# A change to a kernel

A Trainium2 kernel in Tile. Each change is traced through the code before it is run; then its result is given, and at the end why.

## The inputs

From the reference program:

~~~python
D_MODEL = 1024
BATCH = 1
SEQ = 256
DEPTH = 1
ATTN_HEADS = 8
HEAD_DIM = D_MODEL // 16
ATTN_WIDTH = ATTN_HEADS * HEAD_DIM
ROPE_DIM = HEAD_DIM // 4
ROPE_THETA = 500000.0
MOBA_BLOCK = 256
MOBA_TOP_K = 3
QUERY_CHUNK = 64
POOL_WINDOWS = (2, 4, 8, 16)
POOL_GROUPS = len(POOL_WINDOWS)
POOL_WIDTH = D_MODEL // 2
POOL_GROUP_DIM = POOL_WIDTH // POOL_GROUPS
N_BRANCHES = 2
IN_WIDTH = 3 * ATTN_WIDTH + POOL_WIDTH + N_BRANCHES * D_MODEL
D_FF = 2816
CONV_WIDTH = 3
EPS = 1e-6
NEG_INF = -1e30
DEPTH_2 = 2
MLA_HEADS = 8
MLA_NOPE = 64
MLA_ROPE = 32
MLA_V = 64
Q_LORA = 384
KV_LORA = 256
ROPE_BASE = 10000.0
DSA_HEADS = 8
DSA_DIM = 64
IDX_HEADS = 8
IDX_DIM = 32
TOPK_MAX = 256
D_MIX = MLA_HEADS * MLA_V + DSA_HEADS * DSA_DIM
N_EXPERTS = 16
N_GROUPS = 4
EXPERTS_PER_GROUP = N_EXPERTS // N_GROUPS
TOP_K_EXPERTS = 2
GROUP_SCORE_K = 2
D_FF_EXPERT = 512
ALPHA = (2.0 * DEPTH_2) ** 0.25
BETA = (8.0 * DEPTH_2) ** -0.25
Q_BLOCK = 128
LN_EPS = 1e-5
RMS_EPS = 1e-6
def setup_inputs(seed=0):
    out = dict(first_inputs(seed))
    for name, value in second_inputs(seed + 1).items():
        if name != "x":
            out[name + "_2"] = value
    return out
def setup_inputs(seed=0):
    import zlib
    import numpy as np
    out = dict(_drawn_inputs(seed))
    spreads = {}
    factors = {'norm_mix_g': 3.395,
     'q_norm_g': 8.0,
     'k_norm_g': 8.0,
     'norm_ffn_g': 2.992,
     'conv_b': 3.099,
     'q_norm_g_2': 8.0,
     'kv_norm_g_2': 8.0,
     'router_bias_2': 4.12}
    for name, (base, spread) in spreads.items():
        noise = np.random.default_rng([zlib.crc32(name.encode()), seed]).standard_normal(out[name].shape)
        drawn = base * np.exp(spread * noise) if base else spread * noise
        out[name] = __import__('jax').numpy.asarray(drawn.astype(out[name].dtype))
    for name, factor in factors.items():
        out[name] = (out[name] * factor).astype(out[name].dtype)
    return out
~~~

## The kernel

This version passes the check below. Parts that the changes do not touch are left out, as marked.

~~~python
from contextlib import ExitStack
import ml_dtypes
import numpy as np
import concourse.bass as bass
import concourse.tile as tile
from concourse import mybir
from concourse.masks import make_identity
F32 = mybir.dt.float32
F32R = mybir.dt.float32r
BF16 = mybir.dt.bfloat16
I32 = mybir.dt.int32
AF = mybir.ActivationFunctionType
ALU = mybir.AluOpType
AX = mybir.AxisListType
PSUM = bass.MemoryType.PSUM
T = 256
D = 1024
KD = D // 128
DFF = 2816
NF = DFF // 128
WINDOWS = (2, 4, 8, 16)
EPS = 1e-6
NEG = -1e30
ALPHA = 4.0 ** 0.25
RING = 56 * 1024
SPAN = ((0, 128), (128, 256))
def body(tc, a, out, dbg=None, upto=None):
    nc = tc.nc
    te, ve, se, ge, sy = nc.tensor, nc.vector, nc.scalar, nc.gpsimd, nc.sync
    ctx = ExitStack()
    const = ctx.enter_context(tc.tile_pool(name="const", bufs=1))
    wp = ctx.enter_context(tc.tile_pool(name="wp", bufs=1))
    psum = ctx.enter_context(tc.tile_pool(name="psum", bufs=1, space=PSUM))
    ring = wp.ring(RING, name="ring")
    def A(name, shape=(128, 512)):
        return psum.tile(list(shape), F32, tag="A", name=name, bufs=4)
    def H(name, shape=(128, 2, 512)):
        return psum.tile(list(shape), F32, tag="H", name=name, bufs=2)
    def act(name, dt=F32, shape=(128, KD, T)):
        return wp.tile(list(shape), dt, tag="act", name=name, bufs=10)
    def hl8(name, dt=F32R, shape=(128, 2, 1024)):
        return wp.tile(list(shape), dt, tag="hl", name=name, bufs=5)
    def pp8(name, dt=F32, shape=(128, 2, 1024)):
        return wp.tile(list(shape), dt, tag="pp", name=name, bufs=2)
    def t2(name, shape=(128, 384), dt=F32):
        return wp.tile(list(shape), dt, tag="t2", name=name, bufs=4)
    def t1(name, shape=(128, T), dt=F32):
        return wp.tile(list(shape), dt, tag="t1", name=name, bufs=2)
    def pin(i):
        return tc.keep_in_program_order(i)
    def mm(o, l, r, start, stop):
        return te.matmul(o, lhsT=l, rhs=r, start=start, stop=stop, skip_group_check=True)
    def mm3(o, wh, wl, xh, xl, start, stop):
        mm(o, wh, xh, start, False)
        mm(o, wh, xl, False, False)
        return mm(o, wl, xh, False, stop)
    def transposed(o, x, start):
        te.matmul(o, lhsT=x, rhs=ident, is_transpose=True, start=start, stop=False, skip_group_check=True)
    def lo_of(dst, src, hi, eng=None):
        return (eng or ve).tensor_tensor(out=dst, in0=src, in1=hi.bitcast(F32), op=ALU.subtract)
    def split(raw, shape=(1024,), eng=None, tile_=hl8, scale=1.0):
        t = tile_("hl", F32R, (128, 2, 1024))
        n = int(np.prod(shape))
        hi, lo = (t[:, i, 0:n] for i in range(2))
        if len(shape) == 2:
            hi, lo = (v.rearrange("p (a b) -> p a b", b=shape[1]) for v in (hi, lo))
        if raw is not None:
            se.activation(hi, raw, AF.Copy, scale=scale)
            HI["lo"] = lo_of(lo, raw, hi, eng)
        return hi, lo
    HI = {}
    def keep_warm(n, dst):
        for _ in range(n):
            te.transpose(dst, ident, ident)
    behind = const.tile([128, 3], F32, name="behind")
    def after(i, col):
        ve.tensor_scalar(behind[:, i:i + 1], col, 1.0, 1.0, op0=ALU.max, op1=ALU.min)
    def table(func, col):
        se.activation(warm[:, 1:2], col, func, scale=0.0, bias=epsc[0:1, 0:1])
    epsc = const.tile([128, 2], F32, name="epsc")
    ve.memset(epsc[:, 0:1], EPS)
    ve.memset(epsc[:, 1:2], 1e-5 / ALPHA ** 2)
    warm = const.tile([1, 8], F32, name="warm")
    ident = const.tile([128, 128], F32, name="ident")
    make_identity(nc, ident)
    identb = const.tile([128, 128], BF16, name="identb")
    ge.tensor_copy(identb, ident)
    idg = const.tile([128, 192], F32R, name="idg")
    ge.tensor_copy(idg[:, 32:160], ident)
    se.activation(warm[:, 0:2], epsc[0:1], AF.Copy)
    rg = t2("rg", (128, 128))
    se.dma_start(rg[:8], a["norm_mix_g"][0].rearrange("(r c) -> r c", c=128))
    x_tm = act("x_tm", shape=(128, 2, D))
    x_halves = [(x_tm[:, :, c:c + 512], a["x"][0, :, c:c + 512].rearrange("(t p) f -> p t f", p=128)) for c in (0, 512)]
    sy.dma_start(*x_halves[0])
    W = {}
    def load(name, src, shape):
        t = ring.tile(list(shape), F32, name=name)
        sy.dma_start(t, src)
        W[name] = t
    rows = t2("rows", (128, 4, 128))
    VO, n_row = {}, [0, 0, 0, 0]
    def add_rows(key, src, b, r):
        ge.dma_start(rows[n_row[b]:n_row[b] + r, b], src.rearrange("(r c) -> r c", c=128))
        VO[key] = (b, n_row[b])
        n_row[b] += r
    def load_rows():
        for n, r in (("b_gate", 16), ("pool_scale", 4), ("norm_ffn_g", 8), ("conv_b", 44)):
            add_rows(n, a[n][0], 0, r)
        for j in range(3):
            add_rows(f"conv{j}", a["conv_w"][0, j], 1 + j // 2, 44)
        for l in range(2):
            add_rows(f"qn{l}", a["q_norm_g_2"][l], 3, 3)
            add_rows(f"kvn{l}", a["kv_norm_g_2"][l], 3, 2)
            add_rows(f"ln1g{l}", a["ln1_g_2"][l], 3, 8)
            add_rows(f"ln1b{l}", a["ln1_b_2"][l], 3, 8)
        add_rows("ln2g", a["ln2_g_2"][0], 3, 8)
        add_rows("ln2b", a["ln2_b_2"][0], 3, 8)
    w_in = a["w_in"][0]
    for c in range(4):
        for u in range(4):
            if c == u == 0:
                t = W["in00"] = ring.tile([128, 2, 1024], F32, name="in00")
# ... lines 124 to 141 left out
    vg = const.tile([128, 8], F32, name="vg")
    pv = A("pv", (128, 4, 128))
    keep_warm(9, pv[:, 1])
    te.transpose(pv[:, 0, :8], rg[:8], ident[:8, :8])
    se.activation(vg, pv[:, 0, :8], AF.Copy)
    xT = act("xT")
    hh, hl = act("hh", F32R), act("hl", F32R)
    def pre(seq, i, ahead=2, scale=1.0):
        for name, j in seq[pre.done:i + ahead + 1]:
            HI[name, j] = split(W[name][:, j], scale=scale)
        pre.done = max(pre.done, min(i + ahead + 1, len(seq)))
# ... lines 153 to 158 left out
    def x_rows(i):
        for k in range(4 * i, 4 * i + 4):
            for tt in range(2):
                te.transpose(px[i][:, k % 4, tt * 128:(tt + 1) * 128], x_tm[:, tt, k * 128:(k + 1) * 128], ident)
        if i == 0:
            keep_warm(4, pv[:, 1])
        for k in range(4 * i, 4 * i + 4):
            p = px[i][:, k % 4]
# ... lines 167 to 169 left out
            if k == 0:
                lo_of(lo, W["in00"][:, 0], hi)
                after(2, hh[:, 0, T - 1:].bitcast(F32))
                pre(seq, 1, 0, behind[:, 2:3])
    hi, lo = HI["in00", 0] = split(None)
    ve.tensor_copy(hi, W["in00"][:, 0])
    pre.done = 1
# ... lines 177 to 180 left out
    vec = const.tile([128, 86], F32, name="vec")
# ... lines 182 to 190 left out
    CV = VO["conv_b"][1], v0[3]
    def V(n, j):
        b, o = VO[n]
        i = v0[b] + o + j
        if CV[0] <= i < CV[1]:
            return at.conv[:, i - CV[0]:i - CV[0] + 1]
        i -= CV[1] - CV[0] if i >= CV[1] else 0
        return vec[:, i:i + 1]
    def cload(name, shape, src, dt=F32, eng=None):
        t = const.tile(list(shape), dt, name=name)
        (eng or ge).dma_start(t, src)
        return t
    class at:
        pass
    def attention_tile(eng):
        t = act("at", shape=(128, 2048))
        eng.dma_start(t[:, 0:1152], a["c_att"])
        at.maskb = t[:, 0:192].bitcast(BF16)
        at.qrot = t[:, 192:448]
        at.krot = t[:, 448:960].rearrange("p (i t) -> p i t", i=2)
        at.rep = t[:, 448:576].rearrange("p (i m) -> p i m", i=2)
        at.dist = t[:, 960:1152].bitcast(BF16)
        at.dvw = t[:, 1344:1600].rearrange("p (t f) -> p t f", t=2)
        at.rowb = t[:, 1600:1856]
        at.conv = t[:, 1856:2032]
# ... lines 216 to 222 left out
    rw = const.tile([128, (KD + 1) * 16], F32, name="rw")
# ... lines 224 to 227 left out
    st = const.tile([128, 2, 4], F32, name="st")
    rstd1 = const.tile([128, 2], F32, name="rstd1")
# ... lines 230 to 242 left out
        for tt in range(2):
# ... lines 244 to 249 left out
    def tm_evac(c, acc):
        for tt in range(2):
            for h in range(2):
                d = qk[:, tt, h * 512:h * 512 + 512] if c == 0 else (vt, ut)[h][:, tt]
                se.activation(d, acc[tt][h], AF.Copy, scale=rstd1[:, tt:tt + 1])
    acc = [[A(f"tm{tt}{h}") for h in range(2)] for tt in range(2)]
    for k in range(KD):
# ... lines 257 to 260 left out
        if k == 3:
            with tc.issue_after(HI["lo"].ins):
                for i in range(2):
                    ve.tensor_copy(xT[:, 4 * i:4 * i + 4], px[i])
# ... lines 265 to 271 left out
    QT, KT = qkT[:, 0:4], qkT[:, 4:8]
    att = act("att", F32R)
    att_h, att_l = att[:, 0:4], att[:, 4:8]
    rr = const.tile([128, 2, 16], F32, name="rr")
    sm = const.tile([128, 4, 4, 4], F32, name="sm")
    def qk_norm():
        for tt in range(2):
# ... lines 279 to 283 left out
        for tt in range(2):
# ... lines 285 to 298 left out
    def qk_transposes():
        for i, dst in enumerate((QT, KT)):
            pt = H("pt", (128, 4, T))
            for tt in range(2):
                for j in range(4):
                    c0 = i * 512 + j * 128
                    te.transpose(pt[:, j, tt * 128:(tt + 1) * 128], qk[:, tt, c0:c0 + 128], ident)
            se.activation(dst, pt, AF.Copy)
    def pair_of(t):
        return t[:, 0], t[:, 1]
    def softmax_heads(S, n_, scale, nscale, values, hi, lo):
        m = sm[:, n_ % 4].rearrange("p f (h t) -> p f h t", t=2)
        P, PT = (v[:, 0:768].rearrange("p (h c) -> p h c", h=2) for v in pair_of(pp8("P")))
        for tt, (c, n) in enumerate(SPAN):
# ... lines 313 to 317 left out
        for tt, (c, n) in enumerate(SPAN):
# ... lines 319 to 323 left out
        for tt, (c, n) in enumerate(SPAN):
            done = ve.tensor_tensor(out=P[:, :, c:c + n], in0=P[:, :, c:c + n],
                                    in1=m[:, 3, :, tt:tt + 1].to_broadcast([128, 2, n]), op=ALU.mult)
        for i in range(2):
            for b in range(3):
                te.transpose(S[:, i, 128 * b:128 * b + 128], P[:, i, 128 * b:128 * b + 128], ident)
        for i in range(2):
            if i == 0:
# ... lines 332 to 335 left out
        for i in range(2):
            mm(o[64 * i:64 * i + 64, 0], values(0, i), PT[:, i, 0:128], True, True)
        for i in range(2):
            mm(o[64 * i:64 * i + 64, 1], values(0, i), PT[:, i, 128:256], True, False)
        for i in range(2):
            mm(o[64 * i:64 * i + 64, 1], values(1, i), PT[:, i, 256:384], False, True)
        hi, lo = (v.rearrange("p (t c) -> p t c", t=2) for v in (hi, lo))
        se.activation(hi, o, AF.Copy)
        lo_of(lo, o, hi)
        return done, most
    def causal(S):
        for i in range(2):
            for c in (0, 256):
                mm(S[:, i, c:c + 128], identb, at.maskb[:, c:c + 128], False, True)
    def attn1_scores(j):
        S = H("sc")
        for i in range(2):
            r = slice(64 * i, 64 * i + 64)
            mm(S[:, i, 0:128], QT[r, j, 0:128], KT[r, j, 0:128], True, False)
        for i in range(2):
            r = slice(64 * i, 64 * i + 64)
            mm(S[:, i, 128:384], QT[r, j, 128:256], KT[r, j, :], False, False)
        causal(S)
        return S
    pmx = [None]
    def pool_mix():
        pm = act("pm", F32R)
        pmx[0] = pm[:, 0:4], pm[:, 4:8]
        for gg in range(2):
            pp = H("pool")
            for b in range(2):
                g = 2 * gg + b
                o, o2 = pp[:, b, 0:T], pp[:, b, T:2 * T]
                u0, u1 = (ut[:, s, g * 128:(g + 1) * 128] for s in range(2))
                mm(o[:, 0:144], u0, band[:, g, 0:144], True, False)
                mm(o[:, 128:256], u1, band[:, g, 144:272], False, True)
                ps = t2("ps", (128, T))
                se.activation(ps, o, AF.Copy)
                mm(o2, wpool[:, g], ps, True, True)
                h = pmx[0][0][:, g]
                se.activation(h, o2, AF.Copy, scale=V("pool_scale", g))
                ve.scalar_tensor_tensor(out=pmx[0][1][:, g], in0=o2, scalar=V("pool_scale", g), in1=h.bitcast(F32),
                                        op0=ALU.mult, op1=ALU.subtract)
    def fm_out(units, xh, xl, evac, then=None):
        acc = [A("fm", (128, 2, T)) for _ in range(4)]
        n = len(units)
        def one_(k, j):
            wh, wl = HI[units[k]]
            o = acc[j // 2][:, j % 2]
            s = slice(j * 128, (j + 1) * 128)
            mm(o, wh[:, s], xh[:, k], k == 0 and j % 2 == 0, False)
            mm(o, wh[:, s], xl[:, k], False, False)
            mm(o, wl[:, s], xh[:, k], False, k == n - 1)
# ... lines 389 to 400 left out
    def rowbb():
        return at.rowb[:, None, :].to_broadcast([128, 2, T])
    gates = [None, None]
    def gate_evac(c):
        def f(b, ps):
            g = gates[c][:, 2 * b:2 * b + 2]
            ve.tensor_tensor(out=g, in0=ps, in1=rowbb(), op=ALU.mult)
            for i in range(2):
                j = 2 * b + i
                se.activation(gates[c][:, j], gates[c][:, j], AF.Sigmoid, bias=V("b_gate", 8 * c + j))
        return f
    mix = [None, None]
    def pool_evac(b, ps):
        ve.tensor_tensor(out=gates[1][:, 2 * b:2 * b + 2], in0=ps, in1=gates[1][:, 2 * b:2 * b + 2], op=ALU.mult)
    def attn_evac(b, ps):
        g0, g1 = (g[:, 2 * b:2 * b + 2] for g in gates)
        ve.tensor_tensor(out=g0, in0=ps, in1=g0, op=ALU.mult)
        ge.tensor_tensor(out=g0, in0=g0, in1=g1, op=ALU.add)
        h = mix[0][:, 2 * b:2 * b + 2]
        se.activation(h, g0, AF.Copy)
        lo_of(mix[1][:, 2 * b:2 * b + 2], g0, h)
    last = {}
    def x1_evac(b, ps):
        s = slice(2 * b, 2 * b + 2)
        ve.tensor_tensor(out=x1T[:, s], in0=ps, in1=xT[:, s], op=ALU.add)
        for k in (2 * b, 2 * b + 1):
            g = V("norm_ffn_g", k)
            last[0] = se.activation(h2h[:, k], x1T[:, k], AF.Copy, scale=g)
            last[1] = ve.scalar_tensor_tensor(out=h2l[:, k], in0=x1T[:, k], scalar=g, in1=h2h[:, k].bitcast(F32),
                                              op0=ALU.mult, op1=ALU.subtract)
    acc = [[A(f"tm{tt}{h}") for h in range(2)] for tt in range(2)]
    for k in range(KD):
# ... lines 433 to 435 left out
        if k == 5:
            pr = H("pr", (128, 2, 512))
            for b in range(4):
                te.transpose(pr[:, 0, v0[b]:v0[b] + n_row[b]], rows[:n_row[b], b], ident[:n_row[b], :n_row[b]])
            for tt in range(2):
                te.transpose(pr[:, 1, tt * 128:(tt + 1) * 128], rstd1[:, tt:tt + 1].to_broadcast([128, 128]), ident)
            ve.tensor_copy(vec[:, :CV[0]], pr[:, 0, :CV[0]])
            ve.tensor_copy(at.conv, pr[:, 0, CV[0]:CV[1]])
# ... lines 444 to 449 left out
    def heads1():
        for j in range(4):
            S = attn1_scores(j)
            softmax_heads(S, j, 0.125, -0.125, lambda s, i: vt[:, s, (2 * j + i) * 64:(2 * j + i) * 64 + 64],
                          att_h[:, j], att_l[:, j])
# ... lines 455 to 465 left out
    UP = {}
    def up_split(i, ss=(0, 1)):
        c, o = divmod(i, 2)
        for s in ss:
            UP[i, s] = split(W[f"up{c}{s}"][:, :, o * 128:o * 128 + 128], (KD, 128))
    fm_out([(f"out{u}", j) for u in range(4) for j in range(2)], *mix, x1_evac,
           lambda: (up_split(0), up_split(1, (0,))))
    if dbg is not None and upto == "x1":
        sy.dma_start(dbg, x1T)
        ctx.close()
        return
    def row_of(cols):
        pr = A("prow", (128, T))
        for tt in range(2):
            te.transpose(pr[:, tt * 128:(tt + 1) * 128], cols[:, tt:tt + 1].to_broadcast([128, 128]), ident)
        ve.tensor_copy(at.rowb, pr)
    def stats2():
# ... lines 483 to 489 left out
        for tt in range(2):
# ... lines 491 to 499 left out
    DN, ACTV = {}, {}
    def down_split(k):
        c, o = divmod(k, 2)
        with tc.issue_after(last[0].ins), tc.issue_after(last[1].ins):
            DN[k] = split(W[f"down{c}"][:, o], tile_=act)
    UB = [None]
    def up_pair(i):
# ... lines 507 to 512 left out
        for ks in (range(6), range(6, KD)) if i == 0 else (range(KD),):
            for s in range(2):
                wh, wl = UP[i, s]
                for k in ks:
                    mm3(ps[:, s], wh[:, k], wl[:, k], h2h[:, k], h2l[:, k], k == 0 and s * (i == 0) == 0, k == KD - 1)
        return ps
    def up_evac(i, ps):
        u = ubuf[i % 4]
        ve.tensor_tensor(out=u[:, :, 2:], in0=ps, in1=rowbb(), op=ALU.mult)
# ... lines 522 to 531 left out
        ve.tensor_tensor(out=cv[:, 0], in0=cv[:, 0], in1=cv[:, 1], op=ALU.mult)
# ... lines 533 to 535 left out
    def down(k, js=range(8)):
        wh, wl = DN[k]
        ac = ACTV[k]
        for j in js:
            o = yT[j // 2][:, j % 2]
            s = slice(j * 128, (j + 1) * 128)
            mm(o, wh[:, s], ac[:, 0], k == 0 and j % 2 == 0, False)
            mm(o, wh[:, s], ac[:, 1], False, False)
            mm(o, wl[:, s], ac[:, 0], False, k == NF - 1)
    for i in range(NF):
        if True:
            ps = up_pair(i)
            if i == 0:
# ... lines 549 to 556 left out
    for b in range(4):
# ... lines 558 to 560 left out
        ve.tensor_tensor(out=xT2[:, s], in0=yT[b], in1=x1T[:, s], op=ALU.add)
        se.activation(xh2[:, s], xT2[:, s], AF.Copy)
        lo_of(xl2[:, s], xT2[:, s], xh2[:, s])
    if dbg is not None and upto == "x2":
        sy.dma_start(dbg, xT2)
        ctx.close()
        return
    C0 = dict(qa=0, kva=384, kr=640, dq=672, dk=1184, dv=1248, iq=1312, ik=1568, iw=1600)
    ovf = const.tile([128, 2], F32, name="ovf")
    flag = const.tile([1, 1], I32, name="flag")
    m8 = const.tile([128, 2, 8], F32, name="m8")
    R = const.tile([128, 11, 32], F32, name="R")
    selb = const.tile([128, 2, 16], BF16, name="selb")
    gcol = const.tile([128, 8], F32, name="gcol")
    rn = const.tile([128, 4, 4], F32, name="rn")
    def layer_loads(l, again=False):
        def cols(n, c0, c1):
            load(f"{n}{l}", a["w_in_2"][l, :, c0:c1].rearrange("(k p) f -> p k f", p=128), (128, KD, c1 - c0))
        t = W[f"wi{l}"] = ring.tile([128, KD, 296], F32, name=f"wi{l}")
# ... lines 580 to 591 left out
    KINDS = "rraaaaaarrrrrpphhhhh" + "a" + "rrrraaaaaarrrpphhhhh" * 4
    class Experts:
        def __init__(self, l):
            self.l, self.n, self.final = l, 0, []
            self.todo = [(p, m, h, e) for p in range(8) for m in range(3) for h in range(2) for e in range(2)]
            self.todo[2:10] = self.todo[4:10] + self.todo[2:4]
        def pump(self, n):
            while self.n < min(n, len(self.todo)):
                p, m, h, e = self.todo[self.n]
                shape = [128, 4, 512] if m < 2 else [128, 2, D]
                kind = KINDS[self.n]
                name = f"e{self.l}{p}{m}{h}{e}"
                if p == m == 0:
                    self.n += 2
                    for b in range(2):
                        for e in range(2):
                            t = ring.tile([128, 2, 512], F32, name=name)
                            c0 = 512 * h + 256 * b
                            sy.dma_start(t, a["w_gate_2"][self.l, e, c0:c0 + 256].rearrange("(k p) f -> p k f", p=128))
                            for k in range(2):
                                W[f"e{self.l}00{h}{e}", 2 * b + k] = t[:, k]
                    continue
                if kind == "r":
                    t = ring.tile(shape, F32, name=name)
                else:
                    t = dict(a=act, h=hl8, p=pp8)[kind](name, F32, shape)
                src = a[("w_gate_2", "w_up_2", "w_down_2")[m]][self.l, 2 * p + e]
                src = src.rearrange("(k p) f -> p k f" if m < 2 else "(p k) f -> p k f", p=128)[:, shape[1] * h:shape[1] * (h + 1)]
                if p < 6:
                    sy.dma_start(t, src)
                elif p == 7 and m == 2:
                    self.final.append((t, src))
                    if len(self.final) == 4:
                        for c in (slice(0, 768), slice(768, D)):
                            for t_, s_ in self.final:
                                sy.dma_start(t_[:, :, c], s_[:, :, c])
                elif e:
                    for i in range(2):
                        s = slice(i * shape[1] // 2, (i + 1) * shape[1] // 2)
                        for t_, s_ in (self.last, (t, src)):
                            sy.dma_start(t_[:, s], s_[:, s])
                self.last = t, src
                for k in range(shape[1]):
                    W[name, k] = t[:, k]
                self.n += 1
    def transpose_rows(z, evac, one_bank):
        n = 2 if one_bank else 4
        pt = [A("pt", (128, 2, T)) if one_bank else H("pt", (128, 4, T)) for _ in range(KD // n)]
        if one_bank:
            keep_warm(36, pt[3][:, 1, 0:128])
        for tt, k in [(tt, k) for k in range(KD) for tt in range(2)] if one_bank else [(tt, k) for tt in range(2) for k in range(KD)]:
            if not one_bank and tt == 1 and k == 0:
                keep_warm(8, pt[1][:, 3, 128:])
            te.transpose(pt[k // n][:, k % n, tt * 128:(tt + 1) * 128], z(k, tt), ident)
        for k in range(KD):
            evac(k, pt[k // n][:, k % n])
    def some_stats(parts, s6=None, i=0):
        if s6 is None:
            s6 = const.tile([128, 3, 6], F32, name="s6", tag="s6", bufs=2)
        for j, part in enumerate(parts):
            pin(ve.bn_stats(s6[:, i + j], part))
        return s6
    def layer_norm_stats(parts, s6=None):
        n = 3 if s6 else len(parts)
        s6 = s6 or some_stats(parts)
        mv = const.tile([128, 5], F32, name="mv", tag="mv", bufs=2)
        ve.bn_aggr(mv[:, 0:2], s6[:, 0:n])
        se.activation(mv[:, 2:3], mv[:, 1:2], AF.Sqrt, bias=epsc[:, 1:2])
        ve.reciprocal(mv[:, 3:4], mv[:, 2:3])
        return mv
    def normalise(dst, src, mv, eng):
        if eng is se:
            ve.scalar_tensor_tensor(out=mv[:, 4:5], in0=mv[:, 0:1], scalar=-1.0, in1=mv[:, 3:4], op0=ALU.mult, op1=ALU.mult)
            se.activation(dst, src, AF.Identity, scale=mv[:, 3:4], bias=mv[:, 4:5])
        else:
            ve.tensor_scalar(dst, src, mv[:, 0:1], mv[:, 3:4], op0=ALU.subtract, op1=ALU.mult)
    def layer(l, xT, xh, xl, general=False):
        ex = Experts(l)
        def wcol(c, n):
            for g, c0, c1 in (("wa", 0, 672), ("wb", 672, 1184), ("wd", 1184, 1312), ("wi", 1312, 1608)):
                if c < c1:
                    return W[f"{g}{l}"][:, :, c - c0:c - c0 + n]
        iq2, ik2 = act("iq2", F32R, (128, 2, 2, T)), t2("ik2", (128, 2, T), F32R)
        SQ = act("SQ")
# ... lines 676 to 682 left out
        def pieces(ps, eng, sc):
            hi, lo = split(None, (KD, 128))
            for o, n, c in ps:
                se.activation(hi[:, :, o:o + n], wcol(c, n), AF.Copy, scale=sc)
                lo_of(lo[:, :, o:o + n], wcol(c, n), hi[:, :, o:o + n], eng)
            return hi, lo
        tiles = [("iq", 0, None), ("iq", 1, None),
                 ("ikdk", 0, [(0, 32, C0["ik"]), (32, 32, C0["ik"]), (64, 64, C0["dk"])]),
# ... lines 691 to 694 left out
        WS, PS = {}, {}
        def prep(i):
            if i < len(tiles) and i not in WS:
                n, j, ps = tiles[i]
                eng = ge if l and i < 5 or i == 12 else ve
                b = 2 if i < 2 else 1
                sc = behind[:, b:b + 1] if l and i < 5 and not general else 1.0
                WS[i] = pieces(ps, eng, sc) if ps else split(wcol(C0[n] + 128 * j, 128), (KD, 128), eng, scale=sc)
        def proj(i, ahead=1):
            for q in range(ahead + 1):
                prep(i + q)
            if i not in PS:
                both = (0, 1) if i == 0 else (i,)
                for q in both:
# ... lines 709 to 737 left out
        def token_rows():
            pt = A("ptm", (128, 2, 128))
            for tt in range(2):
                te.transpose(pt[:, tt], tmx[:, tt * 128:tt * 128 + 128], ident)
            ve.tensor_scalar(at.dvw[:, :, 32:96], pt[:, :, 32:96], 1 / ALPHA, None, op0=ALU.mult)
            ve.tensor_scalar(at.dvw[:, :, 96:104], pt[:, :, 96:104], 8 ** -0.5, None, op0=ALU.mult)
        def score_terms(heads, q, k):
            for tt in range(2):
                for n, (x, p) in enumerate(((0, 0), (1, 0), (0, 1))):
                    for S, r in heads:
                        o = S[:, 128:384] if tt else S.rearrange("p (a b) -> p a b", b=128)[:, 0:4:3]
                        mm(o, q[r, x, 128 * tt:128 * tt + 128], k[r, p], n == tt == 0, False)
        IS = {}
        def index_scores(g):
# ... lines 752 to 757 left out
            S = IS[g]
# ... lines 759 to 765 left out
        def key_rope():
            r = slice(64, 128)
            pk = A("pkr", (128, 2, T))
            kt = [t1(f"ktmp{i}")[r] for i in range(2)]
            for i in range(2):
                mm(pk[r, i], at.rep[0:32, i], tmx[0:32, :], i == 0, True)
            for i in range(2):
                ve.tensor_tensor(out=kt[i], in0=pk[r, i], in1=at.krot[r, i], op=ALU.mult)
            ve.tensor_tensor(out=kt[0], in0=kt[0], in1=kt[1], op=ALU.add)
            for i in range(2):
                se.activation(kx[r, 4 * i:4 * i + 4], kt[0][:, None, :].to_broadcast([64, 4, T]), AF.Copy)
        selm = t2("selm", (128, 384), BF16)
        def best_keys():
            for r in range(8):
                for tt, (c, n) in enumerate(SPAN):
                    ve.max(out=m8[:, tt], in_=score[:, c:c + n])
                    ve.match_replace(out=score[:, c:c + n], in_to_replace=m8[:, tt], in_values=score[:, c:c + n], imm_value=-3e38)
            ve.tensor_scalar(score, score, -2e38, NEG, op0=ALU.is_gt, op1=ALU.mult)
            ve.tensor_tensor(out=selm, in0=score, in1=at.maskb, op=ALU.add)
# ... lines 785 to 797 left out
        def key_row():
            pr = A("prk", (128, T))
            for tt in range(2):
                te.transpose(pr[:, tt * 128:(tt + 1) * 128], rn[:, 1, 2 + tt:3 + tt].to_broadcast([128, 128]), ident)
            ve.tensor_copy(at.rowb, pr)
        def keys():
# ... lines 804 to 815 left out
        def values_():
            uvh, uvl = split(W[f"uv{l}"].rearrange("p k f -> p (k f)"))
            for tt in range(2):
                ps = A("vps")
                for k in range(2):
                    c = slice(k * 512, k * 512 + 512)
                    t_ = slice(tt * 128, tt * 128 + 128)
                    mm(ps, nh[:, 3 + k, t_], uvh[:, c], k == 0, False)
                    mm(ps, nh[:, 3 + k, t_], uvl[:, c], False, False)
                    mm(ps, nl[:, 3 + k, t_], uvh[:, c], False, k == 1)
                se.activation(vm[:, tt], ps, AF.Copy, scale=rn[:, 2, 2 + tt:3 + tt])
        def queries(g):
            qu = W[f"qu{l}"].rearrange("p k (h c) -> p k h c", c=96)[:, :, 2 * g:2 * g + 2]
            hi, lo = (v.rearrange("p (k h) c -> p k h c", h=2) for v in split(None, (6, 128)))
            for d, c in ((slice(0, 96), slice(0, 96)), (slice(96, 128), slice(64, 96))):
                se.activation(hi[:, :, :, d], qu[:, :, :, c], AF.Copy)
                lo_of(lo[:, :, :, d], qu[:, :, :, c], hi[:, :, :, d])
            ps = A("qp", (128, 2, T))
            for i in range(2):
                for k in range(3):
                    mm3(ps[:, i], hi[:, k, i], lo[:, k, i], nh[:, k], nl[:, k], k == 0, k == 2)
            ve.tensor_tensor(out=qx[:, 2 * g:2 * g + 2], in0=ps, in1=at.qrot[:, None, :].to_broadcast([128, 2, T]), op=ALU.mult)
        def mla_scores(j):
            S = H("sc")
            for tt, (c, n) in enumerate(SPAN):
                for i in range(2):
                    h = 2 * j + i
                    mm(S[:, i, c:c + n], qx[:, h, tt * 128:tt * 128 + 128], kx[:, h, 0:n], tt == 0, False)
            causal(S)
            return S
        def mla_pair(j, S):
            return softmax_heads(S, j, rn[:, 2], rn[:, 3, 0:2], lambda s, i: vm[:, s, (2 * j + i) * 64:(2 * j + i) * 64 + 64],
                                 oh[:, j], ol[:, j])
        def dsa_pair(j):
            S = H("sc")
            score_terms([(S[:, i], slice(64 * i, 64 * i + 64)) for i in range(2)], dq2[:, j], dk2)
            for i in range(2):
                mm(S[:, i, 0:384], slopeI[:, 2 * j + i], at.dist, False, False)
            for i in range(2):
                mm(S[:, i, 0:384], identb, selm, False, True)
            softmax_heads(S, j, 0.125, -0.125, lambda s, i: at.dvw[:, s, 32:96], oh[:, 4 + j], ol[:, 4 + j])
        for i in range(4):
            proj(i)
        if not l:
            table(AF.Sqrt, tmx[0:1, 0:1])
        for i in range(4, 9):
# ... lines 862 to 874 left out
        S = mla_scores(0)
# ... lines 876 to 879 left out
        S = mla_scores(1)
# ... lines 881 to 886 left out
        for i in range(11, 13):
            proj(i)
        if not general:
            ex.pump(12)
        acc = [[A(f"wo{tt}{c}") for c in range(2)] for tt in range(2)]
        WO = {}
        def wo_prep(k):
            if k < 8 and k not in WO:
                with tc.issue_after(first.ins):
                    WO[k] = split(W[f"wo{l}{k // 2}"][:, k % 2])
        def wo_mm(k, tts):
            wh, wl = WO[k]
            for tt in tts:
                xh_, xl_ = (z[:, k, tt * 128:tt * 128 + 128] for z in (oh, ol))
                for c in range(2):
                    s = slice(c * 512, c * 512 + 512)
                    mm(acc[tt][c], xh_, wh[:, s], False, False)
                    mm(acc[tt][c], xh_, wl[:, s], False, False)
                    mm(acc[tt][c], xl_, wh[:, s], False, k == 7)
        for j in range(4):
            dsa_pair(j)
        for tt in range(2):
            for k in range(KD):
                transposed(acc[tt][k // 4][:, (k % 4) * 128:(k % 4) * 128 + 128], xT[:, k, tt * 128:tt * 128 + 128], k % 4 == 0)
        wo_prep(0)
        for k in range(4):
            wo_prep(k + 1)
            wo_mm(k, (0, 1))
        for k in range(4, 8):
            wo_prep(k + 1)
            if k < 5:
                wo_mm(k, (0, 1))
        for tt in range(2):
            for k in (5, 6, 7):
                wo_mm(k, (tt,))
        if not general:
            ex.pump(20)
        z = act("z", shape=(128, 2, KD, 128))
        zh, zl = act("zh", F32R, (128, 2, KD, 128)), act("zl", F32R, (128, 2, KD, 128))
        for tt in range(2):
            mv = layer_norm_stats(acc[tt])
            for c in range(2):
                normalise(z[:, tt, 4 * c:4 * c + 4], acc[tt][c].rearrange("t (k p) -> t k p", p=128), mv, (se, ve)[c])
        xp = act("xp")
        def affine(dst, src, k, eng):
            g, b = V(f"ln1g{l}", k), V(f"ln1b{l}", k)
            if eng is se:
                se.activation(dst, src, AF.Identity, scale=g, bias=b)
            else:
                ve.tensor_scalar(dst, src, g, b, op0=ALU.mult, op1=ALU.add)
        transpose_rows(lambda k, tt: z[:, tt, k], lambda k, ps: affine(xp[:, k], ps, k, (se, ve)[k // 4]), False)
        se.activation(warm[:, 0:1], xp[0:1, 3, 0:1], AF.Sigmoid)
        if dbg is not None and upto == f"xp{l}":
            sy.dma_start(dbg, xp)
            return None
        def residual(sums, tts=range(2)):
            for tt in tts:
                for k in (7, 3, 6, 2, 5, 1, 4, 0):
                    transposed(sums[tt][:, k // 4, 128 * (k % 4):128 * (k % 4) + 128], xp[:, k, tt * 128:tt * 128 + 128], k % 4 == 3)
        part = A("part", (128, T))
        for b in range(2):
            for g in range(4):
                mm(part[32 * g:32 * g + 32], rw[:, 16 * (4 * b + g):16 * (4 * b + g) + 32], xp[:, 4 * b + g], b == 0, b == 1)
        parts = t1("parts", (128, T))
        ve.tensor_copy(parts, part)
        pl = A("pl", (128, 2, 16))
        for tt in range(2):
            mm(pl[:, tt], parts[:, tt * 128:tt * 128 + 128], gsum, True, True)
        def rv(i):
            return R[:, i].rearrange("p (t e) -> p t e", t=2)
        aff, bia, sel, gat, sid = rv(0), rv(1), selb, rv(3), rv(4)
        se.activation(aff, pl, AF.Sigmoid)
        for tt in range(2):
            ge.tensor_copy(zh[:, tt], z[:, tt])
            lo_of(zl[:, tt], z[:, tt], zh[:, tt], ge)
        ve.tensor_tensor(out=bia, in0=aff, in1=rbias[:, None, :].to_broadcast([128, 2, 16]), op=ALU.add)
        b4 = R[:, 1].rearrange("p (g e) -> p g e", e=4)
        cmp = t1("cmp", (128, 2, 8, 4, 4))
        def rank4(out, v, n, c):
            d, o = (cmp[:, i, c:c + n] for i in range(2))
            ve.tensor_tensor(out=d, in0=v[:, :, None, :].to_broadcast([128, n, 4, 4]),
                             in1=v[:, :, :, None].to_broadcast([128, n, 4, 4]), op=ALU.subtract)
            ve.tensor_tensor(out=o.rearrange("p g i j -> p g (i j)"), in0=d.rearrange("p g i j -> p g (i j)"),
                             in1=tri[:, None, :].to_broadcast([128, n, 16]), op=ALU.is_gt)
            ve.tensor_reduce(out=out, in_=o, axis=AX.X, op=ALU.add)
        rank, two = (R[:, i].rearrange("p (g e) -> p g e", e=4) for i in (10, 5))
        rank4(rank, b4, 8, 0)
        ve.scalar_tensor_tensor(out=two, in0=rank, scalar=1.5, in1=b4, op0=ALU.is_lt, op1=ALU.mult)
        q8 = [R[:, 9, 8 * i:8 * i + 8] for i in range(3)]
        ve.tensor_reduce(out=q8[0], in_=two, axis=AX.X, op=ALU.add)
        rank4(q8[1].rearrange("p (t g) -> p t g", t=2), q8[0].rearrange("p (t g) -> p t g", t=2), 2, 0)
        ve.tensor_scalar(q8[2], q8[1], 0.5, None, op0=ALU.is_lt)
        ve.scalar_tensor_tensor(out=sel.rearrange("p t (g e) -> p (t g) e", e=4), in0=rank,
                                scalar=1.5, in1=q8[2][:, :, None].to_broadcast([128, 8, 4]), op0=ALU.is_lt, op1=ALU.mult)
        total = [H(f"sum{tt}") for tt in range(2)]
        residual(total)
        pkb = A("rank", (128, 512))
        pk = pkb[:, 0:32].rearrange("p (t e) -> p t e", t=2)
        keep_warm(16, pkb[:, 128:256])
        U, O1 = upb[:, 0], upb[:, 1]
        mm(pk[:, 0], U, sel[:, 0], True, True)
        mm(pk[:, 1], O1, sel[:, 0], True, False)
        mm(pk[:, 1], U, sel[:, 1], False, True)
        keep_warm(6, pkb[:, 128:256])
        ve.scalar_tensor_tensor(out=sid, in0=pk, scalar=1.0, in1=sel, op0=ALU.add, op1=ALU.mult)
        XG, GS, Y, S6 = {}, {}, {}, {}
        def slots(q):
            G = t2("G", (128, 2, 256), F32R)
            for tt in range(2):
                ve.tensor_tensor(out=G[:, tt].rearrange("p (e s) -> p e s", s=64), in0=iota64[:, None, :].to_broadcast([128, 4, 64]),
                                 in1=sid[:, tt, 4 * q:4 * q + 4, None].to_broadcast([128, 4, 64]), op=ALU.is_equal)
            GS[q] = G
        def gather(q, bs=range(4)):
            G = GS[q]
            if q not in XG:
                XG[q] = act("xg", shape=(128, KD, 256))
            xg = XG[q]
            for b in bs:
                pg = A("pg", (128, 2, 256))
                for tt in range(2):
                    for i in range(2):
                        k = 2 * b + i
                        mm(pg[:, i], zh[:, tt, k], G[:, tt], tt == i == 0, False)
                        mm(pg[:, i], zl[:, tt, k], G[:, tt], False, tt == 1)
                for i in range(2):
                    affine(xg[:, 2 * b + i], pg[:, i], 2 * b + i, (se, ve)[i])
        def gate_up(p, m):
            ps = A("gu")
            xg = XG[p // 2]
            for h in range(2):
                if p == m == 0 and h == 1:
                    gather(0, (2, 3))
                for k in range(4):
                    for e in range(2):
                        c = 128 * (p % 2) + 64 * e
                        mm(ps[64 * e:64 * e + 64], xg[:, 4 * h + k, c:c + 64], W[f"e{l}{p}{m}{h}{e}", k],
                           h == 0 and k == 0, h == 1 and k == 3)
            return ps
        GTs = {}
        def slot_rows(p):
            pt = A("pgt", (128, 288))
            g0, g1 = (GS[p // 2][:, tt, 128 * (p % 2):128 * (p % 2) + 128] for tt in range(2))
            mm(pt[:, 160:288], g1, idg[:, 32:160], True, False)
            mm(pt[:, 0:160], g0, idg[:, 0:160], False, False)
            mm(pt[:, 0:32], g1, idg[:, 160:192], False, True)
            for e in range(2):
                r, x = slice(64 * e, 64 * e + 64), 2 * p + e
                ve.tensor_reduce(out=gcol[r, p:p + 1], in_=pt[r, x:x + 17:16], axis=AX.X, op=ALU.add)
            GTs[p] = t1("GT", (128, T), F32R)
            se.activation(GTs[p], pt[:, 32:288], AF.Copy)
        def combine(p, cs=(0, 1), s=slice(0, 512)):
            GT, y = GTs[p], Y[p]
            for c in cs:
                for i in range(2):
                    for tt in range(2):
                        mm(total[tt][:, c, s], GT[:, tt * 128:tt * 128 + 128], y[:, i, c * 512 + s.start:c * 512 + s.stop], False, p == 7 and i == 1)
        def dense_experts():
            sums = act("sums", shape=(128, 2, 2, 512))
            for tt in range(2):
                se.activation(sums[:, tt], total[tt], AF.Copy)
                total[tt] = sums[:, tt]
            for e in range(16):
                wg = []
                for m, n in enumerate(("w_gate_2", "w_up_2", "w_down_2")):
                    src = a[n][l, e].rearrange("(k p) f -> p k f" if m < 2 else "(p k) f -> p k f", p=128)
                    for h in range(2):
                        r = 4 if m < 2 else 2
                        t = ring.tile([128, r, 512 * 4 // r], F32, name="dw")
                        sy.dma_start(t, src[:, r * h:r * h + r])
                        wg.append(t)
                aT = act("daT", shape=(128, 4, 512))
                for j in range(4):
                    ps = A("dgu", (128, 2, T))
                    for m in range(2):
                        for k in range(KD):
                            mm(ps[:, m], wg[2 * m + k // 4][:, k % 4, j:512:4], xp[:, k], k == 0, k == KD - 1)
                    sg = t2("dsg", (128, T))
                    se.activation(sg, ps[:, 0], AF.Silu)
                    ve.tensor_tensor(out=aT[:, j, 0:T], in0=ps[:, 1], in1=sg, op=ALU.mult)
                for tt in range(2):
                    for c in range(2):
                        s = slice(c * 512, c * 512 + 512)
                        ps = A("ddn")
                        for k in range(4):
                            mm(ps, aT[:, k, tt * 128:tt * 128 + 128], wg[4 + k // 2][:, k % 2, s], k == 0, k == 3)
                        d = sums[:, tt, c]
                        ve.scalar_tensor_tensor(out=d, in0=ps, scalar=gat[:, tt, e:e + 1], in1=d, op0=ALU.mult, op1=ALU.add)
        def gates_():
            ve.scalar_tensor_tensor(out=gat, in0=sid, scalar=0.5, in1=aff, op0=ALU.is_gt, op1=ALU.mult)
            ve.tensor_reduce(out=R[:, 7, 2:4], in_=gat, axis=AX.X, op=ALU.add)
            ve.reciprocal(R[:, 7, 4:6], R[:, 7, 2:4])
            ve.scalar_tensor_tensor(out=gat, in0=gat, scalar=1 / ALPHA, in1=R[:, 7, 4:6, None].to_broadcast([128, 2, 16]), op0=ALU.mult, op1=ALU.mult)
        def routed_experts():
            ex.pump(21)
            slots(0)
            gather(0, range(2))
            gates_()
            gv = idg.rearrange("p (a b) -> p a b", b=32)[:, 0:6:5]
            ve.tensor_copy(gv[:, :, 0:16], gat)
            lo_of(gv[:, :, 16:32], gat, gv[:, :, 0:16])
            count = A("count", (128, 16))
            for tt in range(2):
                mm(count, O1, sel[:, tt], tt == 0, tt == 1)
            ve.tensor_reduce(out=ovf[:, l:l + 1], in_=count, axis=AX.X, op=ALU.max)
            if l == 1:
                ve.tensor_tensor(out=flag, in0=ovf[0:1, 0:1], in1=ovf[0:1, 1:2], op=ALU.max)
            for p in range(8):
                ex.pump(12 * p + 22)
                psg = gate_up(p, 0)
                ex.pump(12 * p + 24)
                sg = t2("sg", (128, 512))
                se.activation(sg, psg, AF.Silu)
                if p == 7:
                    table(AF.Sqrt, sg[0:1, 0:1])
                slot_rows(p)
                psu = gate_up(p, 1)
                ex.pump(12 * p + 28)
                ve.scalar_tensor_tensor(out=sg, in0=psu, scalar=gcol[:, p:p + 1], in1=sg, op0=ALU.mult, op1=ALU.mult)
                if p:
                    combine(p - 1, (0,))
                if p % 2 == 1 and p < 7:
                    slots(p // 2 + 1)
                pt = A("pact", (128, 4, 128))
                for k in range(4):
                    te.transpose(pt[:, k], sg[:, k:512:4], ident)
                aT = t2("aT", (128, 4, 128))
                se.activation(aT, pt, AF.Copy)
                if p:
                    combine(p - 1, (1,))
                pd = [A("pd") for _ in range(2)]
                def down(h, c, s=slice(0, 512), b=None):
                    for k in range(2):
                        for e in range(2):
                            mm(pd[c if b is None else b][64 * e:64 * e + 64, s], aT[:, 2 * h + k, 64 * e:64 * e + 64],
                               W[f"e{l}{p}2{h}{e}", k][:, c * 512 + s.start:c * 512 + s.stop], h == 0 and k == 0, h == 1 and k == 1)
                y = Y[p] = act("y", F32R, (128, 2, D))
                def rows_out(c, s=slice(0, 512), b=None):
                    h_, l_ = (y[:, i, c * 512 + s.start:c * 512 + s.stop] for i in range(2))
                    ps = pd[c if b is None else b][:, s]
                    se.activation(h_, ps, AF.Copy)
                    lo = lo_of(l_, ps, h_)
                    if b is not None:
                        pin(lo)
                if p == 7:
                    for h in range(2):
                        down(h, 0)
                    rows_out(0)
                    s, t = slice(0, 256), slice(256, 512)
                    for h in range(2):
                        down(h, 1, s)
                    after(2, y[:, 1, 511:512].bitcast(F32))
                    combine(7, (0,))
                    for tt in range(2):
                        S6[tt] = some_stats([total[tt][:, 0]])
                    rows_out(1, s)
                    pd.append(A("pd"))
                    for h in range(2):
                        down(h, 1, t, 2)
                    combine(7, (1,), s)
                    rows_out(1, t, 2)
                    for tt in range(2):
                        some_stats([total[tt][:, 1, s]], S6[tt], 1)
                    combine(7, (1,), t)
                    for tt in range(2):
                        some_stats([total[tt][:, 1, t]], S6[tt], 2)
                    break
                for h in range(2):
                    for c in range(2):
                        down(h, c)
                ex.pump(12 * p + 32)
                for c in range(2):
                    rows_out(c)
                if p % 2 == 1:
                    gather(p // 2 + 1)
        if general:
            gates_()
            dense_experts()
        else:
            routed_experts()
        if l == 1:
            gb = act("gb", shape=(128, 2, D))
            for i, n in enumerate(("ln2_g_2", "ln2_b_2")):
                sy.dma_start(gb[:, i], a[n][1].partition_broadcast(128))
        z2 = act("z2", shape=(128, 2, D))
        for tt in range(2):
            mv = layer_norm_stats([total[tt][:, c] for c in range(2)], S6.get(tt))
            if l == 0:
                normalise(z2[:, tt].rearrange("t (c f) -> t c f", c=2), total[tt], mv, (se, ve)[tt])
                continue
            for c in range(2):
                s = slice(c * 512, c * 512 + 512)
                v, g, b = z2[:, tt, s], gb[:, 0, s], gb[:, 1, s]
                ve.scalar_tensor_tensor(out=v, in0=total[tt][:, c], scalar=mv[:, 0:1], in1=g, op0=ALU.subtract, op1=ALU.mult)
                if tt == 0:
                    se.activation(v, v, AF.Copy, scale=mv[:, 3:4])
                    ge.tensor_tensor(out=v, in0=v, in1=b, op=ALU.add)
                else:
                    ve.scalar_tensor_tensor(out=v, in0=v, scalar=mv[:, 3:4], in1=b, op0=ALU.mult, op1=ALU.add)
                (sy, se)[tt].dma_start(out[0, tt * 128:tt * 128 + 128, s], v)
        if l == 1:
# ... lines 1187 to 1189 left out
        def evac2(k, ps):
            if k // 2 % 2 == 0:
                pin(se.activation(xT_[:, k], ps, AF.Identity, scale=V("ln2g", k), bias=V("ln2b", k)))
            else:
                pin(ve.tensor_scalar(xT_[:, k], ps, V("ln2g", k), V("ln2b", k), op0=ALU.mult, op1=ALU.add))
            if k % 4 == 3:
                for s in (slice(k - 3, k - 1), slice(k - 1, k + 1)):
                    pin(se.activation(xh_[:, s], xT_[:, s], AF.Copy))
                    pin(lo_of(xl_[:, s], xT_[:, s], xh_[:, s]))
            if k == 7:
                after(1, xT_[:, 7, T - 1:])
        transpose_rows(lambda k, tt: z2[:, tt, k * 128:k * 128 + 128], evac2, not general)
        return xT_, xh_, xl_
    keep = ctx.enter_context(tc.tile_pool(name="keep", bufs=1, space=bass.MemoryType.DRAM)).tile([128, KD, T], F32, name="keep")
    ge.dma_start(keep, xT2)
    state = (xT2, xh2, xl2)
    for l in range(2):
        layer_loads(l)
        state = layer(l, *state)
        if state is None:
            break
        if dbg is not None and upto == f"xo{l}":
            sy.dma_start(dbg, state[0])
            break
    if dbg is None:
        need = nc.values_load(flag[0:1, 0:1], min_val=0, max_val=T)
        with tc.If(need > 64):
# ... lines 1217 to 1222 left out
            for l in range(2):
                layer_loads(l, True)
                state = layer(l, *state, general=True)
    ctx.close()
def constants():
# ... lines 1228 to 1271 left out
_CONST = constants()
_INS = [
# ... lines 1274 to 1278 left out
def kernel(**inputs):
# ... lines 1280 to 1283 left out
    for name, v in [(n, inputs[n]) for n in _INS] + list(_CONST.items()):
        v = np.ascontiguousarray(v)
        arrays[f"in_{name}_dram"] = v
        args[name] = nc.dram_tensor(f"in_{name}_dram", v.shape, mybir.dt.from_np(v.dtype), kind="ExternalInput").ap()
    out = nc.dram_tensor("out_0_dram", (1, T, D), F32, kind="ExternalOutput").ap()
# ... lines 1289 to 1293 left out
~~~

## The check

Each version is built for the chip and then run in the instruction-level simulator with its race detector on. The run must end, and the outputs must be finite and agree with the reference within bounds. A version can fail by a data race, a semaphore race, a deadlock, NaN or inf, wrong values, a read of memory that it has not written, or a refusal by the build. The simulator fills memory that was never written with NaN and refuses most reads of bytes that still belong to an earlier tile. Tile gives a tile its slot at its first write; tiles of one tag take their slots in the order in which the code first writes them, while other ready work may be reordered; a deadlock over slots is found when the kernel is built.

## Change 1, to the kernel above

~~~diff
--- before.py
+++ after.py
@@ -55,7 +55,7 @@
         mm(o, wh, xl, False, False)
         return mm(o, wl, xh, False, stop)
     def transposed(o, x, start):
-        te.matmul(o, lhsT=x, rhs=ident, is_transpose=True, start=start, stop=False, skip_group_check=True)
+        return te.matmul(o, lhsT=x, rhs=ident, is_transpose=True, start=start, stop=False, skip_group_check=True)
     def lo_of(dst, src, hi, eng=None):
         return (eng or ve).tensor_tensor(out=dst, in0=src, in1=hi.bitcast(F32), op=ALU.subtract)
     def split(raw, shape=(1024,), eng=None, tile_=hl8, scale=1.0):
@@ -942,7 +942,9 @@
         def residual(sums, tts=range(2)):
             for tt in tts:
                 for k in (7, 3, 6, 2, 5, 1, 4, 0):
-                    transposed(sums[tt][:, k // 4, 128 * (k % 4):128 * (k % 4) + 128], xp[:, k, tt * 128:tt * 128 + 128], k % 4 == 3)
+                    t = transposed(sums[tt][:, k // 4, 128 * (k % 4):128 * (k % 4) + 128], xp[:, k, tt * 128:tt * 128 + 128], k % 4 == 3)
+                    if not general:
+                        pin(t)
         part = A("part", (128, T))
         for b in range(2):
             for g in range(4):
@@ -979,10 +981,11 @@
         ve.scalar_tensor_tensor(out=sel.rearrange("p t (g e) -> p (t g) e", e=4), in0=rank,
                                 scalar=1.5, in1=q8[2][:, :, None].to_broadcast([128, 8, 4]), op0=ALU.is_lt, op1=ALU.mult)
         total = [H(f"sum{tt}") for tt in range(2)]
-        residual(total)
+        if general:
+            residual(total)
         pkb = A("rank", (128, 512))
         pk = pkb[:, 0:32].rearrange("p (t e) -> p t e", t=2)
-        keep_warm(16, pkb[:, 128:256])
+        keep_warm(32, pkb[:, 128:256])
         U, O1 = upb[:, 0], upb[:, 1]
         mm(pk[:, 0], U, sel[:, 0], True, True)
         mm(pk[:, 1], O1, sel[:, 0], True, False)
@@ -1039,7 +1042,7 @@
             for c in cs:
                 for i in range(2):
                     for tt in range(2):
-                        mm(total[tt][:, c, s], GT[:, tt * 128:tt * 128 + 128], y[:, i, c * 512 + s.start:c * 512 + s.stop], False, p == 7 and i == 1)
+                        pin(mm(total[tt][:, c, s], GT[:, tt * 128:tt * 128 + 128], y[:, i, c * 512 + s.start:c * 512 + s.stop], False, p == 7 and i == 1))
         def dense_experts():
             sums = act("sums", shape=(128, 2, 2, 512))
             for tt in range(2):
@@ -1101,18 +1104,22 @@
                 slot_rows(p)
                 psu = gate_up(p, 1)
                 ex.pump(12 * p + 28)
-                ve.scalar_tensor_tensor(out=sg, in0=psu, scalar=gcol[:, p:p + 1], in1=sg, op0=ALU.mult, op1=ALU.mult)
+                pin(ve.scalar_tensor_tensor(out=sg, in0=psu, scalar=gcol[:, p:p + 1], in1=sg, op0=ALU.mult, op1=ALU.mult))
                 if p:
                     combine(p - 1, (0,))
+                else:
+                    residual(total, (0,))
                 if p % 2 == 1 and p < 7:
                     slots(p // 2 + 1)
                 pt = A("pact", (128, 4, 128))
                 for k in range(4):
-                    te.transpose(pt[:, k], sg[:, k:512:4], ident)
+                    pin(te.transpose(pt[:, k], sg[:, k:512:4], ident))
                 aT = t2("aT", (128, 4, 128))
                 se.activation(aT, pt, AF.Copy)
                 if p:
                     combine(p - 1, (1,))
+                else:
+                    residual(total, (1,))
                 pd = [A("pd") for _ in range(2)]
                 def down(h, c, s=slice(0, 512), b=None):
                     for k in range(2):
@@ -1125,8 +1132,7 @@
                     ps = pd[c if b is None else b][:, s]
                     se.activation(h_, ps, AF.Copy)
                     lo = lo_of(l_, ps, h_)
-                    if b is not None:
-                        pin(lo)
+                    pin(lo)
                 if p == 7:
                     for h in range(2):
                         down(h, 0)
~~~

### Trace

1. The hunks, in order.
 - `transposed` now returns its instruction.
 - `residual`: each transpose is pinned when not `general`. It reads `xp` (tag "act") and `ident`, and writes `sums[tt]` (tag "H").
 - After `total = [H(...)...]`, `residual(total)` runs only if `general`. `keep_warm` goes from 16 to 32 transposes into `pkb[:, 128:256]` (tag "A").
 - `combine`: each matmul into `total` is pinned.
 - In `routed_experts`, the Vector product into `sg` and the four transposes of `sg` are pinned. At p = 0, `residual(total, (0,))` stands before the `sg` transposes and `residual(total, (1,))` after them.
 - `rows_out`: `pin(lo)` is now unconditional.

2. `transposed` returning a value: its other caller, the `acc` loop, ignores the result. `pin(t)` receives an instruction, as `pin(ve.bn_stats(...))` does. This closes.

3. Are the accumulation flags on `total` still right? For each tt the order is k = 7, 3, 6, 2, 5, 1, 4, 0, with start at k % 4 == 3. So k = 7 opens bank 1 (columns 384 to 511) and k = 3 opens bank 0. The other k of each bank follow with start False on columns whose bits are clear, and are overwritten. The Trainium skill's PSUM page says `first_mm` clears bits over the bank and quadrants written, not data. `combine(0, ...)` first runs at p = 1, after both residual calls in the code, and adds with start False. Every column is seeded first, since both write the same tile and Tile tracks that. This closes.

4. Warm transposes: 32 trips write `pkb[:, 128:256]`, while `pk` is columns 0 to 31 of the same bank. `mm(pk[:, 0], U, sel[:, 0], True, True)` comes later with start True and nothing reads columns 128 to 255. The warm writes use the same engine and bank as before. Harmless.

5. `total` in "H" (2 slots): the earlier H tiles are the two `pt` of `transpose_rows(..., False)`, read out by the `xp` affines. No H tile is first written between `total` and the p = 0 residual, so these two slots are free when wanted.

6. The move lengthens the life of `xp`. Its readers in the routed path are the router matmuls (`part`), the Sigmoid table touch and `residual`. `gather` reads `zh` and `zl`; only `dense_experts` reads `xp` otherwise, and it is not called there. So `xp` keeps its "act" slot until the last transpose of `residual(total, (1,))`. Question: do ten slots (`bufs=10`) still suffice up to that point?

7. Act tiles taken by the weight stream. `KINDS` begins `rraaaaaarrrrrpphhhhh`: indices 0 and 1 are r, 2 to 7 are a, 8 to 12 are r, 13 and 14 are p, 15 to 19 are h; index 20 is a; 21 to 24 are r; 25 to 30 are a. After the reshuffle `todo[2:8]` holds the four m = 1 tiles of p = 0 and the two m = 2, h = 0 tiles of p = 0. They are pumped by `ex.pump(12)`, giving six act tiles. The m = 1 ones are read by `gate_up(0, 1)`, and the m = 2 ones by `down` at p = 0. All six are alive until well inside trip p = 0.

8. Act tiles after that, in first-write order: `z`, `xp`, then `zh` and `zl`. While `zh` and `zl` are being made, the live tiles are 6 + `z` + `xp` + `zh` + `zl` = 10. This just fits. The last reads of `z` are `ge.tensor_copy(zh[:, tt], z[:, tt])` and the `lo_of` for `zl`, after which its slot returns: 9 live.

9. `routed_experts` starts with `ex.pump(21)`, which does index 20, kind "a": entry 12 + 8, the m = 2, h = 0, e = 0 weights of p = 1, read only in trip p = 1. Live: 6 + `zh` + `zl` + `xp` + this one = 10. Both `zh` and `zl` stay alive for `gather(1)` to `gather(3)`.

10. Next, `gather(0, range(2))` executes `XG[q] = act("xg", ...)` and `affine(xg[:, 2 * b + i], ...)`, whose first write needs an eleventh slot. In the old code `residual(total)` had no dependence on `xg`, so `xp` could be released and its slot served `xg`: 10 again, matching the capacity exactly. In the new code `xp` must be released by the residual calls inside trip p = 0.

11. Could another tile be released instead? The six weight tiles wait on `gate_up(0, 1)` and `down`. Within `gate_up(0, 1)`, the matmul `mm(ps[...], xg[:, 4 * h + k, c:c + 64], W[...], k)` reads `xg` itself. Index 20 waits on trip 1. `zh` and `zl` wait on later gathers, and `gather(0)` too reads them. Every remaining tile but `xp` has a reader after `xg`. Any further live act tile, such as the attention constants, would only make the count worse.

12. Could the scheduler hoist the residual ahead of the stalled gather? The first call, tt = 0, follows the pinned Vector product in the code. If pins order only within one engine, and only behind other pinned instructions, its transposes have no pinned TensorE predecessor in this stretch and could be hoisted, since they need only `xp`, `ident` and H slots. The second call is different: the code pins `te.transpose(pt[:, k], sg[:, k:512:4], ident)` on the same engine immediately before it. So `residual(total, (1,))` must come after those transposes even under the narrow reading of the pin.

13. Following the chain: `sg` is written by `se.activation(sg, psg, AF.Silu)` from `gate_up(0, 0)`, whose matmuls read `xg`. Those need the affine writes into `xg`, which need a slot. The only slot that could open is that of `xp`, whose release depends on all its accessors, including the tt = 1 residual. That residual is pinned after the `sg` transposes. The cycle is: `xg` slot, `xp` release, residual tt = 1, `sg` transposes, Silu, gate matmuls, `xg`. Nothing in it depends on timing.

14. Remaining places. The pinned `combine` matmuls and pinned `lo` follow code order, and their data dependencies also run forward, so they add no backward edge. `total` is still read in trip 7 after the pinned matmuls that Tile tracks. In the `general` pass `residual(total)` stays in its old place with unpinned transposes.

15. Weighing: the flags, H slots and PSUM writes close. The act count reaches 11 against 10 at the first write of `xg` in layer 0, on every schedule that honours the pins. The left-out lines (`proj`, `keys`, `layer_loads`) can add live act tiles but cannot release the ten counted. The forecast is a slot deadlock, found when the kernel is built. The residual doubt is the exact meaning of `keep_in_program_order`.

Verdict before the run: it deadlocks (chance of passing: 6 in 100).

### Result

The version deadlocked.

~~~text
DeadlockException: Deadlock detected!
Tile e01201_5317 (needed by I-5318, InstDMACopy from kernel.py::621) is waiting for a slot of tag 'ring_64_79' of pool 'wp' (bufs=1); live tiles on the bytes of that tag's free slots: e00000_4780, e00000_4782.
Tile e01210_5358 (needed by I-5359, InstDMACopy from kernel.py::621) is waiting for a slot of tag 'ring_64_80' of pool 'wp' (bufs=1); live tiles on the bytes of that tag's free slots: e00000_4784, e00000_4786.
Tile xg_5284 (needed by I-5294, InstActivation from kernel.py::934) is waiting for a slot of tag 'act' of pool 'wp' (bufs=10); all of that tag's slots are held by e00100_4788, e00101_4790, e00110_4792, e00111_4794, e00200_4796, e00201_4798, e01200_5279, xp_5167, zh_5145, zl_5146.
Tile e01211_5360 (needed by I-5361, InstDMACopy from kernel.py::621) is waiting for a slot of tag 'ring_64_81' of pool 'wp' (bufs=1); live tiles on the bytes of that tag's free slots: e00010_4800, e00010_4802.
Tile e02000_5389 (needed by I-5390, InstDMACopy from kernel.py::621) is waiting for a slot of tag 'ring_64_82' of pool 'wp' (bufs=1); live tiles on the bytes of that tag's free slots: e00010_4804, e00010_4806.
Tile e02111_5446 (needed by I-5447, InstDMACopy from kernel.py::621) is waiting for a slot of tag 'ring_64_83' of pool 'wp' (bufs=1); live tiles on the bytes of that tag's free slots: e00210_4808.
Tile e02200_5452 (needed by I-5453, InstDMACopy from kernel.py::621) is waiting for a slot of tag 'ring_64_84' of pool 'wp' (bufs=1); live tiles on the bytes of that tag's free slots: e00211_4810.
Tile e02201_5454 (needed by I-5455, InstDMACopy from kernel.py::621) is waiting for a slot of tag 'ring_64_85' of pool 'wp' (bufs=1); live tiles on the bytes of that tag's free slots: e01000_5128.
Tile e02210_5473 (needed by I-5474, InstDMACopy from kernel.py::621) is waiting for a slot of tag 'pp' of pool 'wp' (bufs=2); all of that tag's slots are held by e01001_5130, e01010_5132.
[cut]
~~~

## Trying a fix

Steps 8 to 13 already found this fault. `xg_5284` waits for one of ten "act" slots while `xp_5167` awaits the later residual; `e01200_5279`, pumped early by `ex.pump(21)`, holds a slot no trip 0 work needs. One repair is to let `xg` be written before it.

~~~diff
--- before.py
+++ after.py
@@ -1081,5 +1081,4 @@
             ve.scalar_tensor_tensor(out=gat, in0=gat, scalar=1 / ALPHA, in1=R[:, 7, 4:6, None].to_broadcast([128, 2, 16]), op0=ALU.mult, op1=ALU.mult)
         def routed_experts():
-            ex.pump(21)
             slots(0)
             gather(0, range(2))
~~~

At the first write of `xg`, six weights, `zh`, `zl` and `xp` fill nine slots, so `xg` takes the tenth. `ex.pump(22)` then brings index 20, which can wait for a weight released by `gate_up(0, 1)` and is read only in trip 1. The risk is `y` of trip 0: it again needs the slot of `xg`, freed by the unpinned `gate_up(1, 1)`, while its `lo` is now pinned. No backward edge shows there. Chance of passing: 82 in 100.

The patched version passed the check.

The run confirms that the early load filled the tenth slot; it was not made on a chip. The patch cures the fault for the check and keeps the whole change, pins included. It gives up the early issue of the `e01200` load. The cause's "a slot no trip 0 work needs" is false: `xg` needs that slot, and only the weights in it are unread in trip 0. `ex.pump(21)` placed after `gather(0, range(2))` is untested.

## Why change 1 failed

The rule: an "act" tile gets its slot at its first write, as the check states, and the slot returns only after all the tile's accessors. Before the change `residual(total)` stood right after `total` was made, so `xp` could end without any work that reads `xg`. That, and not a spare slot, protected the early pump.

On a chip. The build stops while the instructions are being ordered, so no program exists and nothing reaches a chip.

The trace in hindsight. Steps 10 to 13 decided it, and the cycle they found holds. Step 11 left open whether attention constants held a slot; the message shows none. Step 12 guessed at the reach of `keep_in_program_order`; the results agree with ordering at least on one engine, but do not show whether it reaches across engines. Step 14's acceptance of the pins on `combine` and `lo` is borne out by the patched version, which keeps them. That version also keeps the late, pinned residual, so the move fails only together with the early load that fills the tenth slot.

To carry over. When the last reads of a tile are moved later in a full slot tag, count that tag's live tiles at each first write in between, and check whether a program-order pin or a data dependence puts the moved reads behind work that needs the waiting tile. Then look for a tile loaded earlier than its readers need, whose first write can move behind the waiting one.
